# A change to a kernel

A Trainium2 kernel in raw Bass. Each change is traced through the code before it is run; then its result is given, and at the end why.

## The inputs

From the reference program:

~~~python
D_MODEL = 1024
BATCH = 1
SEQ = 256
DEPTH = 2
DEC_BATCH = 8
DEC_SEQ = 1
PAST_LEN = 2048
PAGE_SIZE = 128
N_EVEN = (DEPTH + 1) // 2
N_ODD = DEPTH // 2
SSD_HEAD_DIM = 64
SSD_HEADS = 16
D_SSD = SSD_HEADS * SSD_HEAD_DIM
SSD_GROUPS = 4
SSD_HEADS_PER_GROUP = SSD_HEADS // SSD_GROUPS
SSD_STATE = 128
SSD_CONV = 4
SSD_CHUNK = 128
SSD_CONV_DIM = D_SSD + 2 * SSD_GROUPS * SSD_STATE
DT_MIN = 0.001
DT_MAX = 0.1
GMLP_CHUNK = 128
GMLP_GROUPS = 8
D_GMLP = D_MODEL
GMLP_GROUP_DIM = D_GMLP // GMLP_GROUPS
IN_DIM = D_SSD + SSD_CONV_DIM + SSD_HEADS + 2 * D_GMLP
MIX_DIM = D_SSD + D_GMLP
D_CONF = D_MODEL
CONF_KERNEL = 31
D_FF = 2816
N_EXPERTS = 8
TOP_K = 2
RMS_EPS = 1e-6
LN_EPS = 1e-5
kernel_name = "hybrid_ssd_gmlp_conformer_moe_step"
~~~

The reference program's inputs, by name, type and shape:

~~~text
x_prompt: float32 [1, 256, 1024]
x_sample: float32 [8, 1, 1024]
state_ssm: float32 [1, 8, 16, 64, 128]
state_ssd_conv: float32 [1, 8, 3, 2048]
state_conf_conv: float32 [1, 8, 30, 1024]
norm_mix_even: float32 [1, 1024]
w_in_even: float32 [1, 1024, 5136]
ssd_conv_w: float32 [1, 4, 2048]
ssd_conv_b: float32 [1, 2048]
ssd_dt_bias: float32 [1, 16]
ssd_a_log: float32 [1, 16]
ssd_d: float32 [1, 16]
ssd_norm: float32 [1, 1024]
gmlp_ln_g: float32 [1, 1024]
gmlp_ln_b: float32 [1, 1024]
gmlp_w_s: float32 [1, 8, 128, 128]
gmlp_b_s: float32 [1, 8, 128]
w_out_even: float32 [1, 2048, 1024]
norm_ffn_even: float32 [1, 1024]
ffn_w_gate: float32 [1, 1024, 2816]
ffn_w_up: float32 [1, 1024, 2816]
ffn_w_down: float32 [1, 2816, 1024]
norm_mix_odd: float32 [1, 1024]
conf_w1: float32 [1, 1024, 2048]
conf_b1: float32 [1, 2048]
conf_dw_w: float32 [1, 31, 1024]
conf_dw_b: float32 [1, 1024]
conf_ln_g: float32 [1, 1024]
conf_ln_b: float32 [1, 1024]
conf_w2: float32 [1, 1024, 1024]
conf_b2: float32 [1, 1024]
norm_ffn_odd: float32 [1, 1024]
moe_router: float32 [1, 1024, 8]
moe_w_gate: float32 [1, 8, 1024, 2816]
moe_w_up: float32 [1, 8, 1024, 2816]
moe_w_down: float32 [1, 8, 2816, 1024]
final_norm: float32 [1024]
~~~

## The kernel

This version passes the check below. Parts that the changes do not touch are left out, as marked.

~~~python
from contextlib import ExitStack
import concourse.bass as bass
from concourse import mybir
F32 = mybir.dt.float32
I32 = mybir.dt.int32
ALU = mybir.AluOpType
ACT = mybir.ActivationFunctionType
AX = mybir.AxisListType
P = 128
D = 1024
DC = D // P
TP = 256
TS = 8
T = TP + TS
BLK = 3
ROWS = (P, P, TS)
XBC = 16
HEADS = 16
HD = 64
GR = 4
NST = 128
FF = 2816
FC = FF // P
EXP = 8
FIRST_EXPERT = 0
SEQ_RANK = (0, 2, 4, 3, 5, 1, 6, 7)
SEQ_CAP = (64, 96, 64, 96, 64, 128, 64, 64)
STATIC = 7
XROUNDS = 4
PIECES = 24
RING_PIECES = 12
RING_COLS = 33792
UPS = DC
DOWNS = 2 * DC
SEGS = ((0, 3), (3, 6), (6, 9), (9, 11))
WIDE = [P * (b1 - b0) for b0, b1 in SEGS]
HALF = 11 * P
CUT = 510
GATE_BANKS = {64: (0, 1, 2, 3), 96: (6, 7, 0, 1, 2, 3), P: (0, 1, 2, 6, 7, 3)}
UP_BANKS = {64: (6, 7, 0, 1), 96: (6, 7, 0, 1, 2, 3), P: (0, 1, 2, 6, 7, 3)}
FULLS = {cap: len(banks) - 1 for cap, banks in GATE_BANKS.items()}
HTK = (0, 2, 4, 1, 3, 5)
def exits(cap):
    if cap == 64:
        return [(k, 0, P, 0, P * b0, b1 - b0, 0, P, 0) for k, (b0, b1) in enumerate(SEGS)]
    if cap == 96:
        out = [(0, 0, P, 1, 0, 3, 0, P, 0), (1, 0, 64, 1, WIDE[0], 3, 0, P, 0), (1, 64, P, 1, WIDE[0], 2, 0, P, 0)]
        return out + [(2 + k, 0, P, 0, P * b0, b1 - b0, 0, P, 0) for k, (b0, b1) in enumerate(SEGS)]
    out = []
    for r in range(2):
        for b0, b1 in SEGS:
            nb, q0 = b1 - b0, 0
            while q0 < P:
                j, at = divmod(P * b0 + nb * q0, CUT)
                q1 = min(P, q0 + (CUT - at) // nb)
                out.append((3 * r + j, 0, P, r, P * b0, nb, q0, q1, at))
                q0 = q1
    return out
EXITS = {cap: exits(cap) for cap in (64, 96, P)}
def turns(cap):
    if cap == 64:
        return [(UP_BANKS[64][k], k + 1, 0) for k in range(4)]
    if cap == 96:
        return [(6, 1, 0), (7, 3, 0)] + [(k, 4 + k, 0) for k in range(4)]
    return [(0, 2, 0), (1, 4, 0), (2, 6, 0), (6, 8, 0), (7, 10, 0), (3, 12, 0), (0, 6, 1), (1, 12, 2)]
TURNS = {cap: turns(cap) for cap in (64, 96, P)}
TURNS_FIRST = {64: 2, 96: 3, P: 6}
TURNS_OF_DOWN = {64: (1, 2, 3, 4), 96: (3, 4, 5, 6), P: (5, 5, 6, 8)}
def piece_table():
    cols = [2816] * DOWNS + [D * (b1 - b0) for b0, b1 in SEGS for _ in range(2)]
    at, starts = 0, []
    for n in range(PIECES):
        at = 0 if n == RING_PIECES else at
        starts.append(at)
        at += cols[n]
        assert at <= RING_COLS
    before = [range(RING_PIECES, PIECES) if n < RING_PIECES else range(RING_PIECES) for n in range(PIECES)]
    last = [max(m for m in before[n] if starts[m] < starts[n] + cols[n] and starts[n] < starts[m] + cols[m])
            for n in range(PIECES)]
    slots = list(range(RING_PIECES))
    for n in range(RING_PIECES, PIECES):
        slots.append(min(m for m in range(RING_PIECES) if last[m] >= n and m not in slots[RING_PIECES:]))
        assert slots[n] <= last[n]
    return cols, starts, last, slots
COLS, STARTS, LAST_OVER, PIECE_SLOT = piece_table()
EARLY = (7, 0, 1, 6, 8, 2, 3, 4, 5, 9, 10, 11)
EARLY_WAIT = {7: ("cg", 7), 1: ("taps", 4), 6: ("taps", 6), 8: ("taps", 7), 2: ("w2", 3), 4: ("w2", 7), 10: ("ht", 5)}
SLOT_SEMS = ("w_slot0", "mw1", "w_slot1", "w_small0", "w_slot2", "w_small1", "mw6", "w_slot3", "mw8", "w_small2", "mw10",
             "mw11")
KC = 31
PE_CHUNKS = (4, 5, 6, 7)
DVE_CHUNKS = (0, 1, 2, 3)
TAPS_BETWEEN = 15
MEANS_AFTER = ((), (0, 4), (1, 5), (6, 7, 2, 3))
TG = 8
CB = 32
REPL = TP + 4 * (TG - 1)
ITEMS = 1 + EXP * XROUNDS
LOADS = FF // 256
RMS_EPS = 1e-6
LN_EPS = 1e-5
NEG_BIG = -1e30
PARAMS = (("norm_mix_even", 8), ("ssd_conv_b", 16), ("ssd_norm", 8), ("gmlp_ln_g", 8), ("gmlp_ln_b", 8),
          ("norm_ffn_even", 8), ("norm_mix_odd", 8), ("conf_b1", 16), ("conf_dw_b", 8), ("conf_ln_g", 8),
          ("conf_ln_b", 8), ("conf_b2", 8), ("norm_ffn_odd", 8))
COL = {}
for _name, _n in PARAMS:
    COL[_name] = sum(n for _, n in PARAMS[:len(COL)])
PROWS = sum(n for _, n in PARAMS)
COL["ssd_conv_w"] = 128
# ... lines 111 to 113 left out
    def add(name, *drained):
        out.append((name, drained))
# ... lines 116 to 190 left out
    at = [1, 1]
    out = []
    for s in range(EXP + 1):
        cap = SEQ_CAP[min(s, EXP - 1)]
        def use(*banks):
            got = tuple(at[b - 4] if b in banks else None for b in (4, 5))
            for b in banks:
                at[b - 4] += 1
            return got
# ... lines 200 to 208 left out
USES = bank_uses()
STEP4 = USES[EXP]["start"][0] - USES[EXP - 1]["start"][0]
STEP5 = USES[EXP]["start"][1] - USES[EXP - 1]["start"][1]
ROW_BASE = [1 + sum(SEQ_CAP[:s]) for s in range(STATIC)]
YROWS = 1 + sum(SEQ_CAP[:STATIC])
PUTS = {64: 2, 96: 4, P: 1}
PUT_BASE = [16 * sum(PUTS[SEQ_CAP[k]] for k in range(s)) for s in range(EXP)]
LO_BASE = [sum(3 if SEQ_CAP[k] == 96 else 1 for k in range(s)) for s in range(EXP)]
EXIT_BASE = [sum(len(EXITS[SEQ_CAP[k]]) for k in range(s)) for s in range(EXP)]
TURN_BASE = [sum(len(TURNS[SEQ_CAP[k]]) for k in range(s)) for s in range(EXP)]
FULL_BASE = [sum(FULLS[SEQ_CAP[k]] for k in range(s)) for s in range(EXP)]
XEXITS, XTURNS, XFULLS = len(EXITS[SEQ_CAP[STATIC]]), len(TURNS[SEQ_CAP[STATIC]]), FULLS[SEQ_CAP[STATIC]]
def build(nc, i, o):
    TILES = psum_tiles()
    NUM = {name: n for n, (name, _) in enumerate(TILES)}
    RING = 7
    ctx = ExitStack()
    with ctx:
        def sb(name, cols, dt=F32, parts=P):
            return ctx.enter_context(nc.sbuf_tensor(name, [parts, cols], dt))
        sems = {}
        def sem(name):
            if name not in sems:
                sems[name] = ctx.enter_context(nc.semaphore(name))
            return sems[name]
        for _, drained in TILES:
# ... lines 235 to 246 left out
        XT = XTt[:, :].rearrange("p (c t) -> p c t", c=DC)
        H = Ht[:, :].rearrange("p (c t) -> p c t", c=DC)
# ... lines 249 to 258 left out
        def reg(at, n):
            return region[:, at:at + n]
# ... lines 261 to 267 left out
        GV = reg(8496, DC * T).rearrange("p (c t) -> p c t", c=DC)
# ... lines 269 to 286 left out
        Z = mix[:, 0:DC, :]
        U = mix[:, DC:XBC, :]
# ... lines 289 to 294 left out
        def scr(at, n):
            return ring[:, 12288 + at:12288 + at + n]
# ... lines 297 to 313 left out
        bcd = nc.dram_tensor("sample_rows", [TS, 1024], F32).ap()
        BCS = [BCr[:, :, 0:512], BCr[:, :, 512:1024], scr(0, 1024).rearrange("p (s n) -> p s n", s=2),
               big[:, 24576:25600].rearrange("p (s n) -> p s n", s=2)]
        BC_OF = (0, 1, 3, 2, 0, 1, 0, 3)
        BC_FREE = {4: 1, 5: 2, 6: 5, 7: 3}
        BC_ALL = [16 * BC_OF.count(n) for n in range(4)]
        BC_COUNT = [16 * (BC_OF[:k].count(BC_OF[k]) + 1) for k in range(TS)]
        HT = reg(0, FC * T).rearrange("p (f t) -> p f t", f=FC)
        NPE = len(PE_CHUNKS)
# ... lines 323 to 333 left out
        CC = reg(CA0 + 8240, DC * T).rearrange("p (c t) -> p c t", c=DC)
# ... lines 335 to 340 left out
        spread = [nc.dram_tensor(f"spread{n}", [P, REPL + 3], F32).ap() for n in range(NPE)]
        htok = reg(0, 3072).rearrange("p (k d) -> p k d", k=BLK)
# ... lines 343 to 356 left out
        L = rt[:, 0:24]
# ... lines 358 to 373 left out
        NT = EXP + EXP * XROUNDS + 2
# ... lines 375 to 391 left out
        LAST_BANK = ((1, 3), (0, 2), (7, 5))
# ... lines 393 to 400 left out
        xrow = reg(18112, D)
        tint = sb("tint", 10, I32, parts=1)
        rowidx = sb("rowidx", 1 + 2 * BLK, I32)
        hrows = nc.dram_tensor("hrows", [T, D], F32).ap()
        yrows = nc.dram_tensor("yrows", [YROWS, D], F32).ap()
        psum = [ctx.enter_context(nc.psum_tensor(f"ps{b}", [P, 512], F32)) for b in range(8)]
        STAT = psum[7]
        def tile(name):
            return psum[NUM[name] % RING]
        def filled(eng, name):
            eng.wait_ge(sem("psum_full"), NUM[name] + 1)
# ... lines 412 to 416 left out
        NSM = len(small_steps)
        NBIG = len(big_steps)
        LAST_TILE = [("xbc", 4 * k + 3) for k in range(4)] + [(x, 4 * k + 3) for x in "vuz" for k in range(2)]
# ... lines 420 to 423 left out
        DMAS = {"in": 1, "out": 1, "ffn": 2, "down": 1, "conf1": 2, "conf2": 1}
        STEP = {}
# ... lines 426 to 431 left out
        REP_SEMS = [(f"w_small{n}", arrived[f"w_small{n}"]) for n in range(3)] + [(f"copied{n}", BC_ALL[n]) for n in (2, 3)]
        for n in range(3):
            arrived[f"w_small{n}"] += 64
        PIECE_SEMS = [(name, arrived.get(name, 0)) for name in SLOT_SEMS]
        def piece_cols(at):
            return both[:, STARTS[at]:STARTS[at] + COLS[at]]
        for s in range(4):
# ... lines 439 to 441 left out
        def wview(step):
            n, slot, _, _ = STEP[step]
            return ring[:, 4096 * slot:4096 * (slot + 1)] if n < NSM else ring[:, 6144 * slot:6144 * (slot + 1)]
# ... lines 445 to 447 left out
        def act_view(p0, p1, r, a0, nb, q0, q1):
            return act_sb[p0:p1, r, a0:a0 + P * nb].rearrange("p (b q) -> p b q", q=P)[:, :, q0:q1]
        def exit_view(bank, p0, p1, nb, q0, q1, at):
            return psum[bank][p0:p1, at:at + nb * (q1 - q0)].rearrange("p (q b) -> p b q", b=nb)
        block = ctx.enter_context(nc.Block())
        @block.sync
        def _(sp):
# ... lines 455 to 478 left out
            for s in small_steps + big_steps:
# ... lines 480 to 508 left out
                for to, of in pieces:
                    sp.dma_start(to, of).then_inc(sem(name), 16)
                if n == 0:
                    sp.dma_start(wdt[:, 0:DC * 16].rearrange("p (c n) -> p c n", c=DC),
# ... lines 513 to 527 left out
                for d in range(4):
                    w = REPL - (d == 3)
                    sp.dma_start(rep[n][CB * d:CB * (d + 1), :, 0:w],
                                 spread[n][:, d:d + w].rearrange("(j q) t -> q j t", j=4)).then_inc(
                        sem(REP_SEMS[n][0]), 16)
            def weights_of(e):
                return tuple(i[f"moe_w_{name}"][0, e] for name in ("gate", "up", "down"))
            def load_piece(of, at):
                if at < DOWNS:
                    c = at % DC
                    dst = piece_cols(at)
                    src = of[at // DC][:, P * c:P * (c + 1), :].rearrange("a p n -> p (a n)")
                else:
                    (b0, b1), r = SEGS[(at - DOWNS) // 2], at % 2
                    dst = piece_cols(at).rearrange("p (b n) -> p b n", b=b1 - b0)
                    first = HALF * r + P * b0
                    src = of[2][:, first:first + P * (b1 - b0), :].rearrange("a (p b) n -> p (a b) n", p=P)
                sp.dma_start(dst, src).then_inc(sem(PIECE_SEMS[PIECE_SLOT[at]][0]), 32)
            def first_expert():
                of = weights_of(slice(FIRST_EXPERT, FIRST_EXPERT + 1))
                for at in EARLY:
                    if at in EARLY_WAIT:
                        filled(sp, EARLY_WAIT[at])
                    if at == 9:
                        sp.wait_ge(sem("res_ready"), 24)
                    if at == RING_PIECES - 1:
                        sp.wait_ge(sem("t_full4"), 1)
                        sp.wait_ge(sem("t_full5"), 1)
                        sp.wait_ge(sem("hrows_stored"), 64)
                    load_piece(of, at)
                for at in range(RING_PIECES, PIECES):
                    sp.wait_ge(sem("w_used"), LAST_OVER[at] + 1)
                    load_piece(of, at)
            def expert(e, seq):
                of = weights_of(bass.ds(e, 1))
                for at in range(PIECES):
                    if at >= RING_PIECES:
                        sp.wait_ge(sem("w_used"), seq * PIECES + (LAST_OVER[at] + 1))
                    else:
                        sp.wait_ge(sem("w_used"), seq * PIECES + (LAST_OVER[at] + 1 - PIECES))
                    load_piece(of, at)
            first_expert()
            sp.wait_ge(sem("ord_ready"), 1)
            def chosen(s):
                return sp.value_load(tint[0:1, s], min_val=0, max_val=EXP - 1)
            with sp.Fori(1, EXP) as s:
                expert(chosen(bass.ds(s + 2, 1)), s)
# ... lines 575 to 588 left out
        def _(pool):
            g = nc.gpsimd
            order = [0]
            def then(ins):
                order[0] += 1
                ins.then_inc(sem("pool_step"), 1)
                pool.wait_ge(sem("pool_step"), order[0])
# ... lines 596 to 623 left out
            def load_state(b):
                pool.dma_start(st[:, b % 4], sdram[:, b]).then_inc(sem(f"st_loaded{b % 4}"), 16)
# ... lines 626 to 632 left out
            def decay(b):
                pool.wait_ge(sem(f"st_loaded{b % 4}"), 16 * (b // 4 + 1))
                s = st[:, b % 4]
                g.tensor_tensor(s, s, bc(drv[:, :, 8 + b], 2, [P, DC, NST]), ALU.mult).then_inc(sem("st_decayed"), 1)
# ... lines 637 to 668 left out
            for c in range(DC):
                last = g.tensor_tensor(ctmp[:, 240 * c:240 * (c + 1)].rearrange("p (b k) -> p b k", b=TS), ccbv[:, c],
                                       bc(wt[:, c, :], 1, [P, TS, 30]), ALU.mult)
            last.then_inc(sem("conv_side"), 1)
            pool.wait_ge(sem("h_ready"), 4 * DC)
            pool.wait_ge(sem("conv_prep"), 2)
# ... lines 675 to 681 left out
            def fetch_rows(s, t):
                cap = SEQ_CAP[min(s + 1, EXP - 1)]
                pool.wait_ge(sem("rows_known"), t + (s + 1))
                if s:
                    pool.wait_ge(sem("t_full5"), t * STEP5 + (USES[s - 1]["gather"][1] + 1))
                pool.sem_inc(sem("fetch_turn"), 1)
                pool.indirect_dma_start(
                    out=xrow[0:cap, :], out_offset=None, in_=hrows[:, :],
                    in_offset=bass.IndirectOffsetOnAxis(ap=rowidx[0:cap, 0:1], axis=0)).then_inc(sem("rows_loaded"), 16)
            def fetch_results(m, k):
                n, at = ROWS[k], 1 + BLK * m + k
                if m:
                    pool.wait_ge(sem("y_added"), k + 1)
                pool.indirect_dma_start(
                    out=yback[k][0:n, :], out_offset=None, in_=yrows[:, :],
                    in_offset=bass.IndirectOffsetOnAxis(ap=rowidx[0:n, at:at + 1], axis=0)).then_inc(sem("y_back"), 16)
# ... lines 698 to 717 left out
        def _(act):
# ... lines 719 to 723 left out
            def square(k, c, SQ):
                if k == 0:
                    act.wait_ge(sem("xT_ready"), 6)
                else:
                    act.wait_ge(sem("res_ready"), 8 * (k - 1) + c + 1)
                a.activation(SQ[:, c, :], (accT if k == 3 else XT)[:, c, :], ACT.Square).then_inc(sem("sq_ready"), 1)
            def load_root_table():
                a.activation(eps[:, 2:3], eps[:, 0:1], ACT.Sqrt)
            def root(name, e):
                act.wait_ge(sem("stat_full"), STATS.index(name) + 1)
                a.activation(rstd[:, :], STAT[:, 0:T], ACT.Sqrt, scale=1.0 / D, bias=eps[:, e:e + 1]).then_inc(
                    sem("stat_read"), 1)
# ... lines 736 to 777 left out
            def sample_bc(k):
                if k == 0:
                    act.wait_ge(sem("bcd_stored"), 16)
                if k >= 4:
                    act.wait_ge(sem("sy_mul"), BC_FREE[k])
                act.dma_start(BCS[BC_OF[k]], bcd[k:k + 1, :].rearrange("a (s n) -> a s n", s=2).broadcast_to(
                    [P, 2, 512])).then_inc(sem(f"copied{BC_OF[k]}"), 16)
# ... lines 785 to 880 left out
            def replicate(n):
                c = PE_CHUNKS[n]
                act.wait_ge(sem("ca_ready"), c + 1)
                if n >= 2:
                    act.wait_ge(sem(REP_SEMS[n - 2][0]), REP_SEMS[n - 2][1] + 64)
                act.dma_start(spread[n], ca[:, c, 0:REPL + 3]).then_inc(sem(f"copied{n % 2}"), 16)
# ... lines 887 to 936 left out
            for k in range(BLK):
                act.dma_start(hrows[P * k:P * k + ROWS[k], :], htok[0:ROWS[k], k, :]).then_inc(sem("hrows_stored"), 16)
            act.dma_start(yrows[0:1, :], htok[64:65, 2, :]).then_inc(sem("hrows_stored"), 16)
            def moe_xg(cap, n4):
                act.wait_ge(sem("t_full4"), n4 + 1)
                a.activation(xg[:, 0:4, 0:cap], psum[4][:, 0:4 * cap].rearrange("p (c j) -> p c j", c=4),
                             ACT.Copy).then_inc(sem("t_free4"), 1)
            def moe_item(s, t):
                cap = SEQ_CAP[s]
                used = PIECES * s + t * PIECES
                def silu(bank, p0, p1, r, a0, nb, q0, q1, at):
                    if bank == FULLS[cap]:
                        act.wait_ge(sem("w_used"), used + UPS)
                    else:
                        act.wait_ge(sem("gate_full"), t * XFULLS + (FULL_BASE[s] + bank + 1))
                    a.activation(act_view(p0, p1, r, a0, nb, q0, q1), exit_view(GATE_BANKS[cap][bank], p0, p1, nb, q0, q1, at),
                                 ACT.Silu).then_inc(sem("moe_silu"), 1)
# ... lines 954 to 980 left out
                for n in range(TURNS_FIRST[cap], len(TURNS[cap])):
                    columns(n)
                act.wait_ge(sem("w_used"), used + PIECES)
                n = 64 if cap == 64 else P
                if s:
# ... lines 986 to 991 left out
                if s < STATIC:
# ... lines 993 to 995 left out
                    if cap == P:
                        act.dma_start(yrows[first:first + P, :], ysb[:, :]).then_inc(sem("y_put"), 16)
                    else:
                        for h in range(2):
# ... lines 1000 to 1025 left out
        def _(dve):
            v = nc.vector
            order = [0]
            def then(ins):
                order[0] += 1
                ins.then_inc(sem("dve_step"), 1)
                dve.wait_ge(sem("dve_step"), order[0])
            def after(ins):
                order[0] += 1
                ins.then_inc(sem("dve_step"), 1)
            def reach():
                dve.wait_ge(sem("dve_step"), order[0])
            def col(name, c):
                return par[:, COL[name] + c:COL[name] + c + 1]
            def norm(k, gain):
                dve.wait_ge(sem("stat_read"), STATS.index(f"norm{k}") + 1)
                then(v.reciprocal(rstd[:, :], rstd[:, :]))
                for c in range(DC):
                    v.scalar_tensor_tensor(out=H[:, c, :], in0=XT[:, c, :], scalar=col(gain, c), in1=rstd[:, :],
                                           op0=ALU.mult, op1=ALU.mult).then_inc(sem("h_ready"), 1)
# ... lines 1046 to 1050 left out
            for k in range(6):
                n = ROWS[k // 2]
                filled(dve, ("xT", k))
                src = tile(("xT", k))[:, :].rearrange("p (c t) -> p c t", c=4)[:, :, 0:n]
                v.tensor_copy(XT[:, 4 * (k % 2):4 * (k % 2) + 4, P * (k // 2):P * (k // 2) + n], src).then_inc(
                    sem("xT_ready"), 1)
            filled(dve, "par")
# ... lines 1058 to 1063 left out
            filled(dve, "cols")
            v.tensor_copy(dfe, tile("cols")[:, 0:24]).then_inc(sem("cols_ready"), 1)
            dve.wait_ge(sem("const_ready"), 1)
            then(v.tensor_reduce(mask32, ident[:, :].rearrange("p (d m) -> p m d", d=4), AX.X, ALU.add))
# ... lines 1068 to 1105 left out
            v.scalar_tensor_tensor(out=adt.rearrange("p (k h) -> p k h", k=BLK),
                                   in0=dta.rearrange("p (k h) -> p k h", k=BLK), scalar=-1.0,
                                   in1=bc(arep, 1, [P, BLK, HEADS]), op0=ALU.mult, op1=ALU.mult).then_inc(
                sem("adt_ready"), 1)
            def layer_norm_mean(name, src, dst_sem):
                dve.wait_ge(sem("stat_full"), STATS.index(name) + 1)
                v.tensor_scalar(muS[:, :], STAT[:, 0:T], 1.0 / D, None, ALU.mult).then_inc(sem("stat_read"), 1)
                dve.wait_ge(sem("stat_read"), STATS.index(name) + 1)
                for c in range(DC):
                    v.tensor_tensor(src[:, c, :], src[:, c, :], muS[:, :], ALU.subtract).then_inc(sem(dst_sem), 1)
            def layer_norm_rstd(name):
                dve.wait_ge(sem("stat_read"), STATS.index(name) + 1)
                then(v.reciprocal(rstd[:, :], rstd[:, :]))
# ... lines 1119 to 1130 left out
            def sample_in(k):
                dve.wait_ge(sem(f"copied{BC_OF[k]}"), BC_COUNT[k])
                v.tensor_tensor(
                    t2.rearrange("p (g r n) -> p g r n", g=GR, r=2),
                    bc(BCS[BC_OF[k]][:, 0].rearrange("p (g n) -> p g n", g=GR), 2, [P, GR, 2, NST]),
                    bc(sxd[:, :, k].rearrange("p (g r) -> p g r", r=2), 3, [P, GR, 2, NST]),
                    ALU.mult).then_inc(sem("t2_ready"), 1)
                dve.wait_ge(sem("t2_ready"), k + 1)
                dve.wait_ge(sem("st_decayed"), k + 1)
                now = st[:, k % 4]
                v.tensor_tensor(now, now, t2.rearrange("p (c n) -> p c n", c=DC), ALU.add).then_inc(sem("st_new"), 1)
            def sample_out(k):
                dve.wait_ge(sem("st_new"), k + 1)
                v.tensor_tensor(
                    t3.rearrange("p (g r n) -> p g r n", g=GR, r=2),
                    bc(BCS[BC_OF[k]][:, 1].rearrange("p (g n) -> p g n", g=GR), 2, [P, GR, 2, NST]),
                    st[:, k % 4].rearrange("p (g r) n -> p g r n", r=2), ALU.mult).then_inc(sem("sy_mul"), 1)
                dve.wait_ge(sem("sy_mul"), k + 1)
                then(v.tensor_reduce(sy[:, :, k], t3.rearrange("p (c n) -> p c n", c=DC), AX.X, ALU.add))
# ... lines 1150 to 1275 left out
            def inverse_root(k):
                dve.wait_ge(sem("stat_read"), STATS.index(f"norm{k}") + 1)
                then(v.reciprocal(rstd[:, :], rstd[:, :]))
            residual(0, "wo", gain="norm_ffn_even")
            inverse_root(1)
            def gated_up(f):
                filled(dve, ("fu", f))
                v.tensor_tensor(HT[:, f, :], tile(("fu", f))[:, 0:T], rstd[:, :], ALU.mult).then_inc(
                    sem("fu_scaled"), 1)
                dve.wait_ge(sem("fu_scaled"), f + 1)
                dve.wait_ge(sem("fg_ready"), f + 1)
                v.tensor_tensor(HT[:, f, :], HT[:, f, :], siluG[:, f % 2, :], ALU.mult).then_inc(sem("fh_ready"), 1)
# ... lines 1288 to 1309 left out
            def tap(chain):
# ... lines 1311 to 1315 left out
                else:
                    dve.wait_ge(sem("dve_step"), last)
                    ins = v.scalar_tensor_tensor(out=dst, in0=ca[:, c, k:k + TP], scalar=col("conf_dw_w", 8 * k + c),
                                                 in1=dst, op0=ALU.mult, op1=ALU.add)
# ... lines 1320 to 1324 left out
            def taps(limit):
                while limit and (chains or waiting):
                    while waiting and len(chains) < 2:
                        chains.append((waiting.pop(0), 0, 0))
                    chain = tap(chains.pop(0))
                    if chain[1] < KC:
                        chains.append(chain)
                    limit -= 1
            for c in range(DC):
# ... lines 1334 to 1354 left out
                if c in DVE_CHUNKS:
                    waiting.append(c)
                if c < DC - 1:
                    taps(TAPS_BETWEEN)
            taps(KC * len(DVE_CHUNKS))
            dve.wait_ge(sem("cc_samples"), DC)
            dve.wait_ge(sem("cc_conv"), len(DVE_CHUNKS))
            dve.wait_ge(sem("cc_taps"), len(PE_CHUNKS))
            layer_norm_mean("lnc_mean", CC, "cc_cent")
            dve.wait_ge(sem("cc_cent"), DC)
            layer_norm_rstd("lnc_var")
            for c in range(DC):
                v.tensor_tensor(CC[:, c, :], CC[:, c, :], rstd[:, :], ALU.mult).then_inc(sem("cc_norm"), 1)
            v.memset(htok[:, 2, :], 0.0).then_inc(sem("moe_zero"), 1)
            after(v.memset(rtok, 0.0))
            v.memset(L, 0.0).then_inc(sem("moe_zero"), 1)
# ... lines 1371 to 1407 left out
            def select(cap, at):
                for b in range(BLK):
                    ins = v.tensor_scalar(Sel[:, b, 0:cap], iota[:, 0:cap], at(b), None, ALU.is_equal)
                ins.then_inc(sem("sel_ready"), 1)
# ... lines 1412 to 1428 left out
            def moe_xg(cap, n5):
                dve.wait_ge(sem("t_full5"), n5 + 1)
                v.tensor_copy(xg[:, 4:8, 0:cap], psum[5][:, 0:4 * cap].rearrange("p (c j) -> p c j", c=4)).then_inc(
                    sem("t_free5"), 1)
# ... lines 1433 to 1469 left out
            def rows_known(s, t):
                cap = SEQ_CAP[min(s + 1, EXP - 1)]
                if s:
                    dve.wait_ge(sem("rows_loaded"), t * 16 + 16 * s)
                v.tensor_copy(rowidx[0:cap, 0:1], psum[4][0:cap, BLK * P:BLK * P + 1]).then_inc(sem("rows_known"), 1)
            def gates_turned(n4):
                dve.wait_ge(sem("t_full4"), n4 + 1)
                v.tensor_copy(SelGT[:, :], psum[4][:, 0:BLK * P]).then_inc(sem("t_free4"), 1)
# ... lines 1478 to 1509 left out
            def moe_item(s, t):
                cap = SEQ_CAP[s]
                used = PIECES * s + t * PIECES
                def multiply(n, bank, p0, p1, r, a0, nb, q0, q1, at):
                    if bank == FULLS[cap]:
                        dve.wait_ge(sem("w_used"), used + DOWNS)
                    else:
                        dve.wait_ge(sem("up_full"), t * XFULLS + (FULL_BASE[s] + bank + 1))
                    dve.wait_ge(sem("moe_silu"), t * XEXITS + (EXIT_BASE[s] + n + 1))
                    to = act_view(p0, p1, r, a0, nb, q0, q1)
                    v.tensor_tensor(to, to, exit_view(UP_BANKS[cap][bank], p0, p1, nb, q0, q1, at), ALU.mult).then_inc(
                        sem("moe_mul"), 1)
# ... lines 1522 to 1543 left out
                moe_xg(SEQ_CAP[min(s + 1, EXP - 1)], t * STEP5 + USES[s]["gather"][1])
                dve.wait_ge(sem("w_used"), used + PIECES)
                if s:
                    dve.wait_ge(sem("y_put"), PUT_BASE[s])
# ... lines 1548 to 1557 left out
                if s == STATIC:
                    dve.wait_ge(sem("banks_read"), t * 6 + 6)
                    for k in range(BLK):
                        n = ROWS[k]
                        for h in range(2):
                            dve.wait_ge(sem("psum_full"), t * 6 + (len(TILES) + 2 * k + h + 1))
                            to = sums[k][h][0:n, :]
                            v.tensor_tensor(to, to, psum[LAST_BANK[k][h]][0:n, :], ALU.add).then_inc(
                                sem("banks_read"), 1)
            def slot_of(at):
                return lambda b: ptab[:, b, at]
# ... lines 1569 to 1597 left out
        def _(pe):
            mm, tr = nc.tensor.matmul, nc.tensor.transpose
            turn = [0]
            def claim(name):
                n = turn[0]
                assert TILES[n][0] == name, (TILES[n][0], name)
                turn[0] += 1
                if n >= RING:
                    for s, value in TILES[n - RING][1]:
                        pe.wait_ge(sem(s), value)
                return psum[n % RING]
            def done(ins):
                ins.then_inc(sem("psum_full"), 1)
            def weights(step):
                _, _, name, value = STEP[step]
                pe.wait_ge(sem(name), value)
                return wview(step)
            def project(name, w, cols, nk, src, fresh=None):
                ps = claim(name)
                for c in range(nk):
                    if fresh:
                        pe.wait_ge(sem(fresh[0]), fresh[1] + c + 1)
                    ins = mm(ps[:, 0:T], w[:, c, cols:cols + P], src[:, c, :], start=c == 0, stop=c == nk - 1)
                done(ins)
            def stat(name, ready, first, SQ, c, n=DC):
                k = STATS.index(name)
                if c == 0 and k:
                    pe.wait_ge(sem("stat_read"), k)
                pe.wait_ge(sem(ready), first + c + 1)
                ins = mm(STAT[:, 0:T], ones[:, :], SQ[:, c, :], start=c == 0, stop=c == n - 1)
                if c == n - 1:
                    ins.then_inc(sem("stat_full"), 1)
            def stat_part(name, ready, SQ):
                pe.wait_ge(sem("stat_read"), STATS.index(name))
                for c in range(DC):
                    g = 32 * (c % 4)
                    pe.wait_ge(sem(ready), c + 1)
                    ins = mm(STAT[g:g + 32, 0:T], ones[:, 0:32], SQ[:, c, :], start=c < 4, stop=c >= 4)
                ins.then_inc(sem("stat_full"), 1)
            def stat_joined(name, part):
                pe.wait_ge(sem("stat_read"), STATS.index(name))
                mm(STAT[:, 0:T], ones[:, :], part, start=True, stop=True).then_inc(sem("stat_full"), 1)
            def keep_busy(n, src):
                for _ in range(n):
                    mm(STAT[:, 0:T], ident[:, :], src, start=True, stop=True)
            def stat_two(k):
                pe.wait_ge(sem("stat_read"), STATS.index(f"norm{k}"))
                pe.wait_ge(sem("sq_summed"), k)
                mm(STAT[:, 0:T], ones[:, :], SQ2[:, 0, :], start=True, stop=False)
                pe.wait_ge(sem("sq_ready"), 8 * k + DC)
                mm(STAT[:, 0:T], ones[:, :], SQ2[:, DC - 1, :], start=False, stop=True).then_inc(sem("stat_full"), 1)
            pe.wait_ge(sem("const_ready"), 1)
            for k in range(6):
# ... lines 1651 to 1657 left out
                done(ins)
            pe.wait_ge(sem("par_loaded"), 16 * (len(PARAMS) + 3))
            ps = claim("par")
            for k in range(4):
# ... lines 1662 to 1824 left out
            AHEAD = 3
# ... lines 1826 to 1893 left out
            MEAN_ORDER = sum(MEANS_AFTER, ())
# ... lines 1895 to 1941 left out
            for s in range(2):
                w = weights(("conf2", s))[:, 0:4096].rearrange("p (c n) -> p c n", c=DC)
                for j in range(4):
                    project(("w2", 4 * s + j), w, P * j, DC, CC, ("cc_ready", 0) if s + j == 0 else None)
                    for c in range(3) if 4 * s + j == 3 else range(4 * s + j - 1, 4 * s + j) if 4 * s + j > 3 else ():
                        logits(c)
            def turn_rows(name, m, k, src):
                ps = claim((name, m))
                n = ROWS[k // 2]
                for j in range(4):
                    c = 4 * (k % 2) + j
                    ins = tr(ps[0:n, P * j:P * (j + 1)], src[:, c, P * (k // 2):P * (k // 2) + n], ident[:, :])
                done(ins)
# ... lines 1955 to 1959 left out
            for m in range(1, 3):
                turn_rows("ht", m, HTK[m], H)
            pe.wait_ge(sem("stat_read"), len(STATS))
            ps = claim("rtok")
            for k in range(BLK):
# ... lines 1965 to 1972 left out
            for k in range(BLK):
                mm(ps[:, 8 * k:8 * k + 8], supper[:, :], mask[:, 8 * k:8 * k + 8], start=True, stop=k == 0)
                for b in range(k):
                    mm(ps[:, 8 * k:8 * k + 8], ones[:, :], mask[:, 8 * b:8 * b + 8], start=False, stop=b == k - 1)
            for b in range(BLK):
                ins = mm(ps[:, 24:32], ones[:, :], mask[:, 8 * b:8 * b + 8], start=b == 0, stop=b == BLK - 1)
            done(ins)
            assert turn[0] == len(TILES)
            keep_busy(3, accT[:, 0, :])
            def gather(cap, value, n4, n5, halves=(0, 1)):
                pe.wait_ge(sem("sel_ready"), value)
                for half in halves:
                    n = (n4, n5)[half]
                    if not isinstance(n, int) or n:
                        pe.wait_ge(sem(f"t_free{4 + half}"), n)
                    for c in range(4):
                        d = 4 * half + c
                        for b in range(BLK):
                            ins = mm(psum[4 + half][:, cap * c:cap * (c + 1)], htok[:, b, P * d:P * (d + 1)],
                                     Sel[:, b, 0:cap], start=b == 0, stop=b == BLK - 1)
                    ins.then_inc(sem(f"t_full{4 + half}"), 1)
            def turn_rows_in(cap, value, n4, n5, looped):
                pe.wait_ge(sem("rows_loaded"), value)
                for half, n in enumerate((n4, n5)):
                    pe.wait_ge(sem(f"t_free{4 + half}"), n)
                    for c in range(4):
                        d = 4 * half + c
                        out, rows = psum[4 + half][:, cap * c:cap * (c + 1)], xrow[0:cap, P * d:P * (d + 1)]
                        if looped:
                            ins = mm(out, rows, ident[0:cap, 0:cap], start=True, stop=True)
                        else:
                            ins = tr(out, rows, ident[0:cap, 0:cap])
                    ins.then_inc(sem(f"t_full{4 + half}"), 1)
            def row_ids(cap, chosen, n4):
                pe.wait_ge(sem("t_free4"), n4)
                pe.wait_ge(sem("sel_ready"), chosen)
                for b in range(BLK):
                    ins = mm(psum[4][0:cap, BLK * P:BLK * P + 1], Sel[:, b, 0:cap], tokid[:, b:b + 1], start=b == 0,
                             stop=b == BLK - 1)
                ins.then_inc(sem("t_full4"), 1)
            def turn_gates(value, n4):
                pe.wait_ge(sem("t_free4"), n4)
                pe.wait_ge(sem("selg_ready"), value)
                for b in range(BLK):
                    ins = tr(psum[4][:, P * b:P * (b + 1)], SelG[:, b, :], ident[:, :])
                ins.then_inc(sem("t_full4"), 1)
            def turn_sums(k, n4, n5):
                n = ROWS[k]
                for h, count in enumerate((n4, n5)):
                    pe.wait_ge(sem(f"t_free{4 + h}"), count)
                    for j in range(4):
                        ins = tr(psum[4 + h][0:n, P * j:P * (j + 1)], accT[:, 4 * h + j, P * k:P * k + n], ident[:, :])
                    ins.then_inc(sem(f"t_full{4 + h}"), 1)
            def moe_item(s, t):
                cap = SEQ_CAP[s]
                def piece(n):
                    slot = PIECE_SLOT[n]
                    loads = PIECE_SLOT.count(slot)
                    name, base = PIECE_SEMS[slot]
                    pe.wait_ge(sem(name), t * (32 * loads) + (base + 32 * (loads * s + n // RING_PIECES + 1)))
                    return piece_cols(n)
                def bank_free(up, at):
                    if s and (UP_BANKS if up else GATE_BANKS)[cap][at] in (6, 7) and (cap == 64 or not up):
                        pe.wait_ge(sem("ysb_lo"), t + LO_BASE[s])
                        pe.wait_ge(sem("ysb_hi"), t + s)
                    if up and (cap != 64 or at >= 2):
                        n = {64: (0, 0, 1, 2), 96: (1, 3, 4, 5, 6, 7), P: (2, 4, 6, 8, 10, 12)}[cap][at]
                        pe.wait_ge(sem("moe_silu"), t * XEXITS + (EXIT_BASE[s] + n))
                def chunk(up, c):
                    w = piece(UPS * up + c)
                    banks = (UP_BANKS if up else GATE_BANKS)[cap]
                    order = list(range(len(banks)))
                    if cap == 96 and not up and c < DC - 1:
                        order = order[2:] + order[:2]
                    for at in order:
                        if c == 0:
                            bank_free(up, at)
                        ps = psum[banks[at]]
                        if cap == P:
                            r, first = at // 3, CUT * (at % 3)
                            n = min(CUT, HALF - first)
                            ins = mm(ps[:, 0:n], xg[:, c, 0:P], w[:, HALF * r + first:HALF * r + first + n],
                                     start=c == 0, stop=c == DC - 1)
                        elif cap == 96 and at < 2:
                            for h in range(2):
                                k = 2 * h + at
                                for r in range(2):
                                    first = HALF * r + P * SEGS[k][0]
                                    rows = 64 * h + 32 * r
                                    ins = mm(ps[rows:rows + 32, 0:WIDE[k]], xg[:, c, 64:96],
                                             w[:, first:first + WIDE[k]], start=c == 0, stop=c == DC - 1)
                        else:
                            k = at - 2 if cap == 96 else at
                            for r in range(2):
                                first = HALF * r + P * SEGS[k][0]
                                ins = mm(ps[64 * r:64 * r + 64, 0:WIDE[k]], xg[:, c, 0:64], w[:, first:first + WIDE[k]],
                                         start=c == 0, stop=c == DC - 1)
                        if c == DC - 1 and at != order[-1]:
                            ins.then_inc(sem("up_full" if up else "gate_full"), 1)
                    ins.then_inc(sem("w_used"), 1)
                def turn_act(n):
                    bank, muls, behind = TURNS[cap][n]
                    pe.wait_ge(sem("moe_mul"), t * XEXITS + (EXIT_BASE[s] + muls))
                    if behind:
                        pe.wait_ge(sem("ht_ready"), t * XTURNS + (TURN_BASE[s] + behind))
                    if cap == P:
                        k, r = (n % 3, n // 3) if n < 6 else (3, n - 6)
                        b0, b1 = SEGS[k]
                    elif cap == 96 and n < 2:
                        b0, b1, r = 3 * n, 3 * n + 3, 1
                    else:
                        (b0, b1), r = SEGS[n - 2 if cap == 96 else n], 0
                    for b in range(b0, b1):
                        rows = 64 if cap == 96 and r and b == 5 else P
                        ins = tr(psum[bank][:, P * (b - b0):P * (b - b0) + rows], act_sb[0:rows, r, P * b:P * (b + 1)],
                                 ident[0:rows, 0:rows])
                    ins.then_inc(sem("t_act"), 1)
                def down(k):
                    b0, b1 = SEGS[k]
                    pe.wait_ge(sem("ht_ready"), t * XTURNS + (TURN_BASE[s] + TURNS_OF_DOWN[cap][k]))
                    ws = []
                    for r in range(2):
# ... lines 2095 to 2104 left out
                        if cap != 96:
                            ins.then_inc(sem("w_used"), 1)
                    if cap == 96:
                        for b in range(b0, b1):
                            for h in range(2):
                                for r in range(2):
                                    at = 64 * h + 32 * r
                                    ins = mm(psum[7][at:at + 32, :], hT32[:, k % 2, b - b0, k // 2, r, :],
                                             ws[r][:, b - b0, 512 * h:512 * (h + 1)], start=b == 0, stop=b == 10)
                        ins.then_inc(sem("w_used"), 2)
                pe.wait_ge(sem("t_free4"), t * STEP4 + ((USES[s - 1]["gather"][0] if s else 0) + 1))
                pe.wait_ge(sem("t_free5"), t * STEP5 + ((USES[s - 1]["gather"][1] if s else 0) + 1))
# ... lines 2117 to 2151 left out
            def drained(banks):
                for n in range(len(TILES) - RING, len(TILES)):
                    if n % RING in banks:
                        for s, value in TILES[n][1]:
                            pe.wait_ge(sem(s), value)
# ... lines 2157 to 2168 left out
STATS = ("norm0", "lnv_mean_part", "lnv_mean", "lnv_var_part", "lnv_var", "norm1", "norm2", "lnc_mean", "lnc_var", "norm3")
_INS = ['x_prompt', 'x_sample', 'state_ssm', 'state_ssd_conv', 'state_conf_conv', 'norm_mix_even', 'w_in_even',
# ... lines 2171 to 2174 left out
_OUTS = [("y_prompt", (1, TP, D)), ("y_sample", (TS, 1, D)), ("ssm_prompt", (1, 1, HEADS, HD, NST)),
# ... lines 2176 to 2178 left out
def kernel(**inputs):
# ... lines 2180 to 2184 left out
    arrays, ins, outs = {}, {}, {}
    for name in _INS:
        a = _np.ascontiguousarray(inputs[name])
        arrays[f"in_{name}_dram"] = a
        ins[name] = nc.dram_tensor(f"in_{name}_dram", a.shape, _mybir.dt.from_np(a.dtype), kind="ExternalInput").ap()
    for name, shape in _OUTS:
        outs[name] = nc.dram_tensor(f"out_{name}_dram", shape, _mybir.dt.float32, kind="ExternalOutput").ap()
# ... lines 2192 to 2195 left out
~~~

## The check

Each version is built for the chip and then run in the instruction-level simulator with its race detector on. The run must end, and the outputs must be finite and agree with the reference within bounds. A version can fail by a data race, a semaphore race, a deadlock, NaN or inf, wrong values, a read of memory that it has not written, or a refusal by the build. The simulator fills memory that was never written with NaN and refuses most reads of bytes that still belong to an earlier tile.

## Change 1, to the kernel above

~~~diff
--- before.py
+++ after.py
@@ -27,11 +27,12 @@
 SEQ_CAP = (64, 96, 64, 96, 64, 128, 64, 64)
 STATIC = 7
 XROUNDS = 4
-PIECES = 24
-RING_PIECES = 12
+PIECES = 16
+RING_PIECES = 6
 RING_COLS = 33792
-UPS = DC
-DOWNS = 2 * DC
+PAIRS = DC // 2
+UPS = PAIRS
+DOWNS = 2 * PAIRS
 SEGS = ((0, 3), (3, 6), (6, 9), (9, 11))
 WIDE = [P * (b1 - b0) for b0, b1 in SEGS]
 HALF = 11 * P
@@ -67,7 +68,7 @@
 TURNS_FIRST = {64: 2, 96: 3, P: 6}
 TURNS_OF_DOWN = {64: (1, 2, 3, 4), 96: (3, 4, 5, 6), P: (5, 5, 6, 8)}
 def piece_table():
-    cols = [2816] * DOWNS + [D * (b1 - b0) for b0, b1 in SEGS for _ in range(2)]
+    cols = [2 * 2816] * DOWNS + [D * (b1 - b0) for b0, b1 in SEGS for _ in range(2)]
     at, starts = 0, []
     for n in range(PIECES):
         at = 0 if n == RING_PIECES else at
@@ -79,14 +80,14 @@
             for n in range(PIECES)]
     slots = list(range(RING_PIECES))
     for n in range(RING_PIECES, PIECES):
-        slots.append(min(m for m in range(RING_PIECES) if last[m] >= n and m not in slots[RING_PIECES:]))
-        assert slots[n] <= last[n]
+        shared = [m for m in range(RING_PIECES) if m <= last[n] and last[m] >= n and m not in slots[RING_PIECES:]]
+        slots.append(min(shared) if shared else max(slots) + 1)
     return cols, starts, last, slots
 COLS, STARTS, LAST_OVER, PIECE_SLOT = piece_table()
 EARLY = (7, 0, 1, 6, 8, 2, 3, 4, 5, 9, 10, 11)
 EARLY_WAIT = {7: ("cg", 7), 1: ("taps", 4), 6: ("taps", 6), 8: ("taps", 7), 2: ("w2", 3), 4: ("w2", 7), 10: ("ht", 5)}
-SLOT_SEMS = ("w_slot0", "mw1", "w_slot1", "w_small0", "w_slot2", "w_small1", "mw6", "w_slot3", "mw8", "w_small2", "mw10",
-             "mw11")
+SLOT_SEMS = ("mw1", "mw6", "mw8", "mw10", "mw11", "w_small2", "w_slot0", "w_slot1", "w_slot2", "w_slot3")
+assert max(PIECE_SLOT) < len(SLOT_SEMS)
 KC = 31
 PE_CHUNKS = (4, 5, 6, 7)
 DVE_CHUNKS = (0, 1, 2, 3)
@@ -534,15 +535,20 @@
                 return tuple(i[f"moe_w_{name}"][0, e] for name in ("gate", "up", "down"))
             def load_piece(of, at):
                 if at < DOWNS:
-                    c = at % DC
+                    first = 2 * P * (at % PAIRS)
                     dst = piece_cols(at)
-                    src = of[at // DC][:, P * c:P * (c + 1), :].rearrange("a p n -> p (a n)")
+                    src = of[at // PAIRS][:, first:first + 2 * P, :].rearrange("a (p i) n -> p (a i n)", i=2)
                 else:
                     (b0, b1), r = SEGS[(at - DOWNS) // 2], at % 2
                     dst = piece_cols(at).rearrange("p (b n) -> p b n", b=b1 - b0)
                     first = HALF * r + P * b0
                     src = of[2][:, first:first + P * (b1 - b0), :].rearrange("a (p b) n -> p (a b) n", p=P)
                 sp.dma_start(dst, src).then_inc(sem(PIECE_SEMS[PIECE_SLOT[at]][0]), 32)
+            def load_half(of, at, half):
+                first = 2 * P * (at % PAIRS)
+                dst = piece_cols(at)[:, 2816 * half:2816 * (half + 1)]
+                src = of[at // PAIRS][:, first:first + 2 * P, :].rearrange("a (p i) n -> p i (a n)", i=2)[:, half]
+                sp.dma_start(dst, src).then_inc(sem(PIECE_SEMS[PIECE_SLOT[at]][0]), 16)
             def first_expert():
                 of = weights_of(slice(FIRST_EXPERT, FIRST_EXPERT + 1))
                 for at in EARLY:
@@ -550,11 +556,11 @@
                         filled(sp, EARLY_WAIT[at])
                     if at == 9:
                         sp.wait_ge(sem("res_ready"), 24)
-                    if at == RING_PIECES - 1:
+                    if at == 2 * RING_PIECES - 1:
                         sp.wait_ge(sem("t_full4"), 1)
                         sp.wait_ge(sem("t_full5"), 1)
                         sp.wait_ge(sem("hrows_stored"), 64)
-                    load_piece(of, at)
+                    load_half(of, at // 2, at % 2)
                 for at in range(RING_PIECES, PIECES):
                     sp.wait_ge(sem("w_used"), LAST_OVER[at] + 1)
                     load_piece(of, at)
@@ -1979,6 +1985,8 @@
             done(ins)
             assert turn[0] == len(TILES)
             keep_busy(3, accT[:, 0, :])
+            def in_pairs(rows, d):
+                return rows.rearrange("t (a p i) -> t a i p", p=P, i=2)[:, d // 2, d % 2]
             def gather(cap, value, n4, n5, halves=(0, 1)):
                 pe.wait_ge(sem("sel_ready"), value)
                 for half in halves:
@@ -1988,7 +1996,7 @@
                     for c in range(4):
                         d = 4 * half + c
                         for b in range(BLK):
-                            ins = mm(psum[4 + half][:, cap * c:cap * (c + 1)], htok[:, b, P * d:P * (d + 1)],
+                            ins = mm(psum[4 + half][:, cap * c:cap * (c + 1)], in_pairs(htok[:, b, :], d),
                                      Sel[:, b, 0:cap], start=b == 0, stop=b == BLK - 1)
                     ins.then_inc(sem(f"t_full{4 + half}"), 1)
             def turn_rows_in(cap, value, n4, n5, looped):
@@ -1997,7 +2005,7 @@
                     pe.wait_ge(sem(f"t_free{4 + half}"), n)
                     for c in range(4):
                         d = 4 * half + c
-                        out, rows = psum[4 + half][:, cap * c:cap * (c + 1)], xrow[0:cap, P * d:P * (d + 1)]
+                        out, rows = psum[4 + half][:, cap * c:cap * (c + 1)], in_pairs(xrow[0:cap, :], d)
                         if looped:
                             ins = mm(out, rows, ident[0:cap, 0:cap], start=True, stop=True)
                         else:
@@ -2029,7 +2037,7 @@
                     slot = PIECE_SLOT[n]
                     loads = PIECE_SLOT.count(slot)
                     name, base = PIECE_SEMS[slot]
-                    pe.wait_ge(sem(name), t * (32 * loads) + (base + 32 * (loads * s + n // RING_PIECES + 1)))
+                    pe.wait_ge(sem(name), t * (32 * loads) + (base + 32 * (loads * s + PIECE_SLOT[:n].count(slot) + 1)))
                     return piece_cols(n)
                 def bank_free(up, at):
                     if s and (UP_BANKS if up else GATE_BANKS)[cap][at] in (6, 7) and (cap == 64 or not up):
@@ -2039,7 +2047,8 @@
                         n = {64: (0, 0, 1, 2), 96: (1, 3, 4, 5, 6, 7), P: (2, 4, 6, 8, 10, 12)}[cap][at]
                         pe.wait_ge(sem("moe_silu"), t * XEXITS + (EXIT_BASE[s] + n))
                 def chunk(up, c):
-                    w = piece(UPS * up + c)
+                    at = UPS * up + c // 2
+                    w = (piece_cols(at) if c % 2 else piece(at))[:, 2816 * (c % 2):2816 * (c % 2 + 1)]
                     banks = (UP_BANKS if up else GATE_BANKS)[cap]
                     order = list(range(len(banks)))
                     if cap == 96 and not up and c < DC - 1:
@@ -2069,7 +2078,8 @@
                                          start=c == 0, stop=c == DC - 1)
                         if c == DC - 1 and at != order[-1]:
                             ins.then_inc(sem("up_full" if up else "gate_full"), 1)
-                    ins.then_inc(sem("w_used"), 1)
+                    if c % 2:
+                        ins.then_inc(sem("w_used"), 1)
                 def turn_act(n):
                     bank, muls, behind = TURNS[cap][n]
                     pe.wait_ge(sem("moe_mul"), t * XEXITS + (EXIT_BASE[s] + muls))
~~~

### Trace

1. The hunks in order.
 - Constants: PIECES 24→16, RING_PIECES 12→6, UPS 8→4, DOWNS 16→8, new PAIRS = 4.
 - piece_table: gate/up pieces are 5632 columns, and slot choice may open new slots.
 - SLOT_SEMS: ten names in a new order, with an assert.
 - load_piece: two rows of weights per partition. load_half: half a piece, +16.
 - first_expert: twelve halves, with the special waits at `2 * RING_PIECES - 1`.
 - in_pairs: column view with step 2, used in gather and turn_rows_in (psum 4, 5).
 - piece: wait value through `PIECE_SLOT[:n].count(slot)`.
 - chunk: one wait per two chunks, half view of the piece, w_used on odd c.

2. Table. Pieces 0..5 start at 0, 5632, 11264, 16896, 22528, 28160 and end at 33792 = RING_COLS, so the assert holds. Pieces 6, 7 start at 0, 5632. Pieces 8..13, of 3072 columns, start at 11264, 14336, 17408, 20480, 23552, 26624. Pieces 14, 15, of 2048, start at 29696, 31744 and end at 33792.
 LAST_OVER for 0..5 is 6, 7, 9, 11, 13, 15. For 6..15 it is 0, 1, 2, 3, 3, 4, 4, 5, 5, 5.

3. Slots. n=6 → 0, 7 → 1, 8 → 2, 9 → 3 (last[3] = 11). n=10 permits m ≤ 3 with last ≥ 10, only 3, which is taken, so it opens 6. n=11 → 4. n=12 → 7. n=13 → 5. n=14 → 8 and n=15 → 9. The maximum is 9 and SLOT_SEMS has ten names, so the assert holds.

4. Does any wait on a shared slot semaphore admit another load's increments? Slot 3 carries pieces 3 and 9. Piece 9 is issued after `w_used >= LAST_OVER[9] + 1 = 4`, which PE reaches only after its wait for piece 3. Piece 3 of the next expert waits for seq*16 + 11 + 1 - 16, past piece 9 of the previous one. The conditions `m <= last[n] and last[m] >= n` give this for all six shared slots. A slot with one load (piece 10) is reissued after w_used seq*16 + 4, beyond the previous expert's use. No ambiguity.

5. Wait values. Slot 0, s=0: piece 0 waits base+32, piece 6 has count 1 and waits base+64. At s=1 piece 0 waits base + 32*3 = base+96, after two loads in s=0 and one more. Piece 10 has loads = 1: base+32, then base+64. In the rounds, t adds 64 or 32 per item, equal to the loads made. The old `n // RING_PIECES` would have given 2 for piece 12, and is replaced.

6. First expert. Early value `at` becomes piece at//2, half at%2, so its columns start at 5632*(at//2) + 2816*(at%2) = 2816*at: exactly the old place. EARLY_WAIT keys, the test at 9 and the test at 11 (2*6-1) therefore guard the same bytes. EARLY holds each of 0..11 once, so every piece gets 16+16 = 32. Two DMAs share one semaphore in flight. The Trainium skill (DMA page) warns that an intermediate value says nothing about landed bytes, but PE waits for the full sum of 32 over base, which needs both completions. That closes it.

7. Do reused names still have earlier traffic? w_slot0..3 now serve pieces 10, 12, 14, 15, issued at w_used ≥ 4, 5, 6, 6, after PE has passed all projection weights. w_small2 (pieces 5, 13) is first incremented at early value 10, after filled ("ht", 5). Its earlier use carries the copies for rep 2, and the taps tiles precede "ht" in PE's order. `PIECE_SEMS` is computed after `arrived[...] += 64`, so the base includes them. replicate waits only on w_small0 and w_small1. mw1, mw6, mw8, mw10, mw11 take slots 0..4 and, as before, carry pieces in the printed lines. The exact arrived entries are in left-out lines, but the lookup is by name and follows the permutation.

8. w_used per expert: chunk increments on c = 1, 3, 5, 7 for gate (4) and up (4). down adds one per r for each of four k (8), or `2` per k at cap 96 (8). The total is 16 = PIECES. ACT waits `used + UPS` = 4, given by the c=7 increment on the last instruction of gate. DVE waits `used + DOWNS` = 8, given by up c=7. The first-expert waits start with w_used ≥ 1 for piece 6, met once gate chunks 0 and 1 have used piece 0, so no cycle forms. The loop body that calls chunk is left out, as is the front part of down; start=c == 0 and stop=c == DC - 1 still describe eight chunks.

9. Overwrite of weights still being read: piece 0 covers chunks 0 and 1, and the signal sits on the last matmul of chunk 1. The Trainium skill (TensorE page) states that matmuls start and end in program order, so both chunks' reads are done. Odd chunk c=1 uses `piece_cols(at)` without a wait, covered by the wait at c=0 for the whole 32. At cap 96 the gate order is rotated while c < 7, and `ins` is still the last issued. Closed.

10. Arithmetic of the pairs. `"a (p i) n -> p (a i n)"` puts row 256a' + 2p + i at partition p, columns 2816*i on. The leading a has size 1, so i and n merge contiguously into 5632 elements, 22528 bytes. load_half, `"p i (a n)"` then `[:, half]`, gives row 256a' + 2p + half at the same columns. chunk c reads half c%2 of piece c//2, so its contraction row p is 256*(c//2) + 2p + c%2.

11. The activation side: `"t (a p i) -> t a i p"` on 1024 columns gives a = 4, and `[:, d // 2, d % 2]` picks column 256*(d//2) + 2p + d%2. This is the same index, for d = 0..7 over both halves. Is there a fill of xg left in the old order? moe_xg on ACT and DVE copies psum[4] and psum[5], and both printed fillers, gather and turn_rows_in, use in_pairs. The router works from H, and down and the result rows do not use this permutation. The sum over 1024 rows is only reordered.

12. Operand legality: the new views keep partitions in dim 0 and step 2 elements within the row over 128 columns, ending at column 1023. That is a plain free-dimension step as the SBUF page allows. The PSUM output is unchanged, in shape and in bank. htok and xrow are written before the same `htok_ready`/`rows_loaded` waits; the view covers no byte outside the old full row. The rows_loaded wait and t_full5 release still guard xrow.

13. Down pieces: 8..15 map by `(at - DOWNS) // 2` to SEGS 0..3 and `at % 2` to r, since DOWNS = 8 is even. Columns D*(b1-b0) match the table. SP's order 6, 7, then 8..15 matches PE's use.

14. Weighing. Slot sharing, counts, early addresses and the row permutation all close. The riskiest new access is the early half load on a shared semaphore into a piece read by two chunks; it closes by the full 32 in piece() and by `if c % 2` on w_used. What remains is how left-out callers of chunk and piece spell their ranges, which gives no printed fault. The forecast is a pass.

Verdict before the run: it passes the check (chance of passing: 88 in 100).

### Result

The version passed the check.

## Why change 1 passed

A near version deadlocked:

~~~text
DeadlockException: Deadlock detected!
simulate(): machine quiescent with 54 timeline(s) still parked — deadlock:
  core 0 I-1273: parked on SemWait { wait: SyncWait { sync_type: semaphore, id: 232, ant_name: Some("t_act"), wait_mode: sem_ge_imm, wait_value: Some(4), wait_reg: None }, receive_overhead_ns: 8 }
  core 0 I-2943: parked on SemWait { wait: SyncWait { sync_type: semaphore, id: 172, ant_name: Some("w_used"), wait_mode: sem_ge_imm, wait_value: Some(16), wait_reg: None }, receive_overhead_ns: 7 }
[cut]
~~~

From that version to this one:

~~~diff
--- before.py
+++ after.py
@@ -2038,5 +2038,5 @@
                     loads = PIECE_SLOT.count(slot)
                     name, base = PIECE_SEMS[slot]
-                    pe.wait_ge(sem(name), t * (32 * loads) + (base + 32 * (loads * s + n // RING_PIECES + 1)))
+                    pe.wait_ge(sem(name), t * (32 * loads) + (base + 32 * (loads * s + PIECE_SLOT[:n].count(slot) + 1)))
                     return piece_cols(n)
                 def bank_free(up, at):
~~~

The weak place is how PE counts loads on a slot semaphore. Gate and up pieces hold 5632 columns and down pieces 3072 or 2048, so the ten pieces of the second pass over the ring (6 and 7 of up, 8 to 15 of down) cannot pair one to one with six slots. `piece_table` gives pieces 6, 7, 8, 9, 11 and 13 to slots 0 to 5, and pieces 10, 12, 14 and 15 to new slots 6 to 9. `PIECE_SLOT[:n].count(slot)` counts earlier loads on the same slot: 1 for piece 9, 0 for piece 10. Each wait then equals the 32s actually issued.

The near version kept `n // RING_PIECES`. For piece 10 at s = 0 that asks for base + 64, but its slot has received only 32. The next 32 comes from the next expert's load, which SP issues only at `w_used` 20; PE, stopped at piece 10, cannot reach that. Pieces 12, 14 and 15 would ask for base + 96 after one load. The parked waits for `w_used` 16, which is `used + PIECES` at s = 0, and for `t_act` 4, the fourth turn at cap 64, are likely the engines behind PE. The message as cut does not show the wait of PE itself.

In the kernel before the change, twelve later pieces took twelve slots once each, so the division equalled the count. The rule comes from the code.

The trace in hindsight. The forecast was right. Steps 3 and 5 decided it: they found the single-load slots and computed the wait values from the count. Step 5 also named the old quotient, 2 for piece 12; the first wait that fails with it is that of piece 10, where the quotient is 1 and the count 0. The recount confirms the starts, LAST_OVER, the slots, the 16 increments of w_used and the row index 256*(c//2) + 2p + c%2. Steps 7, 8 and 11 rested partly on left-out lines: the `arrived` entries, the front of `down` and the callers of `chunk`. The run settles those doubts for the simulator, not for a chip.

To carry over. When a change lets ring pieces share semaphores unevenly, recompute for each piece how many earlier pieces use its semaphore, and compare that with the value awaited, the pieces with a single load included.
